# A change to a kernel

A Trainium2 kernel in raw Bass. Each change is traced through the code before it is run; then its result is given, and at the end why.

## The inputs

From the reference program:

~~~python
D_MODEL = 2048
BATCH = 1
SEQ = 256
DEPTH = 2
DEC_BATCH = 1
DEC_SEQ = 64
PAST_LEN = 256
CHUNK = 64
N_A = (DEPTH + 1) // 2
N_C = DEPTH // 2
EPS = 1e-6
RET_HEADS = 8
RET_DK = 128
RET_DV = 128
RET_WIDTH = RET_HEADS * RET_DV
POOL_WINDOWS = (2, 4, 8, 16)
POOL_GROUPS = 4
POOL_WIDTH = D_MODEL // 2
POOL_GROUP_DIM = POOL_WIDTH // POOL_GROUPS
POOL_BUF = max(POOL_WINDOWS) - 1
IN_A = 2 * RET_HEADS * RET_DK + 2 * RET_WIDTH + POOL_WIDTH
ML_HEADS = 8
ML_DK = 128
ML_DV = 256
ML_QK = ML_HEADS * ML_DK
ML_V = ML_HEADS * ML_DV
ML_CONV = 4
IN_C = 2 * ML_QK + 2 * ML_V + 2 * ML_HEADS
D_FF = 5632
FFN_CONV = 3
kernel_name = 'streaming_retention_pool_mlstm_convffn'
_drawn_inputs = setup_inputs
def setup_inputs(seed: int = 0) -> dict:
    key = jax.random.key(seed)
    ks = iter(jax.random.split(key, 40))
    nrm = lambda shape, scale: scale * jax.random.normal(next(ks), shape, jnp.float32)
    return {
        'x_prompt': nrm((BATCH, SEQ, D_MODEL), 1.0),
        'x_sample': nrm((DEC_BATCH, DEC_SEQ, D_MODEL), 1.0),
        'state_ret': nrm((N_A, DEC_BATCH, RET_HEADS, RET_DK, RET_DV), 0.3),
        'cache_pool': nrm((N_A, DEC_BATCH, POOL_BUF, POOL_WIDTH), 1.0),
        'state_mlstm_C': nrm((N_C, DEC_BATCH, ML_HEADS, ML_DK, ML_DV), 0.3),
        'state_mlstm_n': nrm((N_C, DEC_BATCH, ML_HEADS, ML_DK), 0.3),
        'state_mlstm_m': nrm((N_C, DEC_BATCH, ML_HEADS), 1.0),
        'cache_mlstm_conv': nrm((N_C, DEC_BATCH, ML_CONV - 1, 2 * ML_QK), 1.0),
        'cache_ffn_conv': nrm((DEPTH, DEC_BATCH, FFN_CONV - 1, D_FF), 1.0),
        'norm_mix': 1.0 + nrm((DEPTH, D_MODEL), 0.02),
        'norm_ffn': 1.0 + nrm((DEPTH, D_MODEL), 0.02),
        'norm_final': 1.0 + nrm((D_MODEL,), 0.02),
        'w_in_a': nrm((N_A, D_MODEL, IN_A), D_MODEL ** -0.5),
        'w_pool': nrm((N_A, POOL_GROUPS, POOL_GROUP_DIM, POOL_GROUP_DIM), POOL_GROUP_DIM ** -0.5),
        'pool_scale': 1.0 + nrm((N_A, POOL_WIDTH), 0.1),
        'w_out_a': nrm((N_A, RET_WIDTH + POOL_WIDTH, D_MODEL), (RET_WIDTH + POOL_WIDTH) ** -0.5),
        'w_in_c': nrm((N_C, D_MODEL, IN_C), D_MODEL ** -0.5),
        'conv_c_w': nrm((N_C, ML_CONV, 2 * ML_QK), 0.5),
        'conv_c_b': nrm((N_C, 2 * ML_QK), 0.01),
        'b_i': nrm((N_C, ML_HEADS), 0.1),
        'b_f': jnp.linspace(3.0, 6.0, ML_HEADS, dtype=jnp.float32)[None, :] + nrm((N_C, ML_HEADS), 0.1),
        'ml_norm': 1.0 + nrm((N_C, ML_V), 0.02),
        'w_out_c': nrm((N_C, ML_V, D_MODEL), ML_V ** -0.5),
        'w_up': nrm((DEPTH, D_MODEL, D_FF), D_MODEL ** -0.5),
        'w_gate': nrm((DEPTH, D_MODEL, D_FF), D_MODEL ** -0.5),
        'ffn_conv_w': nrm((DEPTH, FFN_CONV, D_FF), 0.6),
        'ffn_conv_b': nrm((DEPTH, D_FF), 0.01),
        'w_down': nrm((DEPTH, D_FF, D_MODEL), D_FF ** -0.5),
    }
def setup_inputs(seed=0):
    import zlib
    import numpy as np
    out = dict(_drawn_inputs(seed))
    spreads = {}
    factors = {'norm_final': 2.91, 'ml_norm': 7.11, 'ffn_conv_b': 7.157}
    for name, (base, spread) in spreads.items():
        noise = np.random.default_rng([zlib.crc32(name.encode()), seed]).standard_normal(out[name].shape)
        drawn = base * np.exp(spread * noise) if base else spread * noise
        out[name] = __import__('jax').numpy.asarray(drawn.astype(out[name].dtype))
    for name, factor in factors.items():
        out[name] = (out[name] * factor).astype(out[name].dtype)
    return out
~~~

## The kernel

This version passes the check below. Parts that the changes do not touch are left out, as marked.

~~~python
from contextlib import ExitStack, contextmanager
import numpy as np
import concourse.bass as bass
from concourse import mybir
F32 = mybir.dt.float32
F32R = mybir.dt.float32r
ALU = mybir.AluOpType
ACT = mybir.ActivationFunctionType
P = 128
D_MODEL, SEQ, DEC_SEQ, PAST_LEN = 2048, 256, 64, 256
T = SEQ + DEC_SEQ
HEADS, DK = 8, 128
RET_DV, ML_DV = 128, 256
POOL_WIDTH, POOL_GROUPS, POOL_BUF = 1024, 4, 15
ML_CONV, FFN_CONV = 4, 3
D_FF, EPS = 5632, 1e-6
KT = D_MODEL // P
FT = D_FF // P
BLOCKS = (16, 16, 12)
RING = 4
UK, UM = 4, 2
UW = UK * UM * P
AHEAD = RING - 1
U_HEADS = 0
# ... lines 25 to 32 left out
UNITS = U_FFN1 + FFN_UNITS
PR_HEADS = 0
PR_POOL = PR_HEADS + HEADS * 2
# ... lines 36 to 38 left out
PR_GATES = PR_FFN0 + FFN_PAIRS
PR_ML = PR_GATES + 1
# ... lines 41 to 43 left out
class Layout:
    def __init__(self):
        self.at, self.width = {}, 0
    def add(self, name, width):
# ... lines 48 to 51 left out
COL = Layout()
# ... lines 53 to 58 left out
CON = Layout()
# ... lines 60 to 63 left out
class Count:
    def __init__(self, sem):
        self.sem, self.base, self.n, self.i, self.per = sem, 0, 0, None, 0
    def inc(self, ins):
        ins.then_inc(self.sem, 1)
        self.n += 1
# ... lines 70 to 84 left out
class Unit:
    def __init__(self, first, i=None, per=0):
        assert per % RING == 0
        self.first, self.i, self.per = first, i, per
        self.slot = first % RING
    def plus(self, k):
        return Unit(self.first + k, self.i, self.per)
    def number(self, add=0):
        return self.first + add if self.i is None else self.i * self.per + (self.first + add)
    def turn(self, scale, add):
        known = self.first // RING * scale + add
        return known if self.i is None else self.i * (self.per // RING * scale) + known
    @property
    def exists(self):
        return self.first < UNITS
def trunk_kernel(nc, x_in, weights, w_pool_in, cols_in, consts_in, ret_tables_in, ret_state_in, ml_state_in,
                 y_out, ret_out, pool_out, c_out, m_out, conv_out, ffn_out):
    with ExitStack() as ctx:
        def sb(name, width, dt=F32, parts=P):
            return ctx.enter_context(nc.sbuf_tensor(name, [parts, width], dt))
        def sem(name):
            return ctx.enter_context(nc.semaphore(name))
        x = sb("x", KT * T)
        a_hi, a_lo = sb("a_hi", KT * T, F32R), sb("a_lo", KT * T, F32R)
        b_hi, b_lo = sb("b_hi", KT * T, F32R), sb("b_lo", KT * T, F32R)
        raw = sb("raw", RING * UW)
        w_hi, w_lo = sb("w_hi", RING * UW, F32R), sb("w_lo", RING * UW, F32R)
        cols = sb("cols", COL.width)
        con = sb("con", CON.width)
        rt = sb("rt", T)
# ... lines 115 to 117 left out
        WORK = 11400
        work = sb("work", WORK)
        used = [0]
        def piece(width, restart=False):
            if restart:
                used[0] = 0
            at = used[0]
            used[0] += width
            assert used[0] <= WORK, used
            return work[:, at:at + width]
        EXT = POOL_BUF + SEQ + POOL_BUF + DEC_SEQ
        SC = SEQ + P + DEC_SEQ
        w_pool = piece(2048, restart=True)
# ... lines 131 to 144 stand in the diff
        pool_a, pool_b = (work[:, heads_only + n * EXT:heads_only + (n + 2) * EXT] for n in (0, 2))
        pooled = piece(2 * T)
        pool_rows = piece(8 * 2 * POOL_BUF)
        QE = 3 + SEQ + 3 + DEC_SEQ
        QW = QE - 3
# ... lines 150 to 175 left out
        def two(ap, width=T):
            return ap.rearrange("p (m t) -> p m t", m=2)
        def tile(ap, t):
            return ap[:, bass.ds(t * T, T)]
        def tiles(ap, t):
            return ap[:, bass.ds(t * T, 2 * T)]
        def col(name, i=0, at=0):
            return cols[:, bass.ds(i + (COL[name] + at), 1)]
        ident, ones = con[:, CON["ident"]:CON["ident"] + P], con[:, CON["ones"]:CON["ones"] + P]
        eps, eps4 = con[:, CON["eps"]:CON["eps"] + 1], con[:, CON["eps4"]:CON["eps4"] + 1]
        late = con[:, CON["late"]:CON["late"] + SEQ]
        gb = ctx.enter_context(nc.psum_tensor("gb", [P, 4, 512], F32))
        ab = ctx.enter_context(nc.psum_tensor("ab", [P, 4, 512], F32))
        def bank(b, m):
            return gb[:, 2 * b + m, 0:T]
        def banks(b):
            return gb[:, 2 * b:2 * b + 2, 0:T]
        def both(ap):
            return ap.unsqueeze(1).to_broadcast([P, 2, T])
# ... lines 195 to 211 stand in the diff
        pooled_ready, pool_summed, pool_hi = sems("pooled_ready pool_summed pool_hi")
        conv_ready, up_ready, f_ready, gelu_ready, up_hi = sems("conv_ready up_ready f_ready gelu_ready up_hi")
        gates_dve, gates_act, gates_turned, gates_tok = sems("gates_dve gates_act gates_turned gates_tok")
        qk_conv, g_masked, late_ready, ml_intra, vm_tok_ready, ml_state, ml_var, ml_y, ml_b_ready, qk_silu = sems(
            "qk_conv g_masked late_ready ml_intra vm_tok_ready ml_state ml_var ml_y ml_b_ready qk_silu")
        m_spread, ml_scores, vm_turned, ml_summed, ml_sq_sum = sems(
            "m_spread ml_scores vm_turned ml_summed ml_sq_sum")
        qk_tanh_ready, em_ready, dw_ready, num_sq_ready, ml_std, o_tanh_ready, ml_y_hi = sems(
            "qk_tanh_ready em_ready dw_ready num_sq_ready ml_std o_tanh_ready ml_y_hi")
        y_ready, = sems("y_ready")
# ... lines 222 to 230 left out
        def _(sp):
            def load(u):
                if u.i is not None or u.first >= RING:
                    sp.wait_ge(lo_ready, u.number(1 - RING))
                sp.dma_start(raw[:, u.slot * UW:(u.slot + 1) * UW],
                             weights[bass.ds(u.number(), 1)].rearrange("o p n -> p (o n)"))\
                    .then_inc(raw_loaded[u.slot], 16)
            def loads(first, count):
                with sp.Fori(0, count // RING) as i:
                    for j in range(RING):
# ... lines 241 to 253 stand in the diff
            for j in range(4, 16):
                load(Unit(j))
            with sp.Fori(1, HEADS) as h:
                for j in range(4):
                    load(Unit(8 + j, h, 8))
                sp.wait_ge(ret_intra, h)
                sp.dma_start(ret_table, head_row(ret_tables_in, h)).then_inc(ret_table_loaded, 16)
                for j in range(4, 8):
                    load(Unit(8 + j, h, 8))
                sp.wait_ge(ret_state, h)
                sp.dma_start(head_row(ret_out, h - 1), s_new).then_inc(ret_stored, 16)
                sp.dma_start(ret_s0, head_row(ret_state_in, h)).then_inc(ret_s0_loaded, 16)
            first = U_HEADS + HEADS * 8 + 8
            loads(first, 8)
            sp.wait_ge(ret_state, HEADS)
            sp.dma_start(ret_out[HEADS - 1], s_new).then_inc(ret_stored, 16)
            loads(first + 8, U_FFN0 + 32 - first - 8)
            sp.wait_ge(b_ready, 2 * HEADS)
            sp.dma_start(pool_out, pool_rows).then_inc(rows_stored, 16)
# ... lines 273 to 275 left out
            sp.dma_start(c_in, ml_state_in[0]).then_inc(c_loaded, 16)
            with sp.Fori(1, HEADS) as h:
                for j in range(12):
                    load(Unit(U_ML + j, h, 12))
                sp.wait_ge(ml_state, h)
                sp.dma_start(head_row(c_out, h - 1), c_new).then_inc(c_stored, 16)
                sp.dma_start(c_in, head_row(ml_state_in, h)).then_inc(c_loaded, 16)
            loads(U_OUTC, 12)
            sp.wait_ge(ml_state, HEADS)
            sp.dma_start(c_out[HEADS - 1], c_new).then_inc(c_stored, 16)
            sp.dma_start(conv_out, conv_rows).then_inc(rows_stored, 16)
            sp.dma_start(m_out, g_m[0:HEADS, 0:2]).then_inc(rows_stored, 16)
            loads(U_OUTC + 12, UNITS - U_OUTC - 12)
            sp.wait_ge(f_ready, FT)
            sp.dma_start(ffn_out, ffn_rows[:]).then_inc(rows_stored, 16)
            for g in range(4):
                sp.wait_ge(y_ready, g + 1)
                sp.dma_start(y_out[:, g * 4 * T:(g + 1) * 4 * T], z[:, g * 4 * T:(g + 1) * 4 * T])\
                    .then_inc(y_stored, 16)
            sp.wait_ge(ret_stored, 16 * HEADS)
            sp.wait_ge(c_stored, 16 * HEADS)
            sp.wait_ge(rows_stored, 16 * 4)
            sp.wait_ge(y_stored, 16 * 4)
        @block.gpsimd
        def _(pool):
            step = Count(pool_step)
            def add_square(t, sem_, at):
                pool.wait_ge(pool_step, step.value())
                pool.wait_ge(sem_, at)
                pool.wait_ge(cols_loaded, 16)
# ... lines 306 to 326 stand in the diff
            squares(4, PR_END - KT // 2, KT // 2 - 1)
        @block.tensor
        def _(pe):
            def unit(u, kg, groups, hi, lo, b, taken=None, outs=UM):
                pe.wait_ge(lo_ready, u.number(1))
                if kg == 0 and taken is not None:
                    pe.wait_ge(pair_taken, taken)
                for m in range(outs):
                    for k in range(UK):
                        at = u.slot * UW + (k * outs + m) * P
                        t = (kg * UK + k) * T
                        for n, (w, v) in enumerate(((w_hi, hi), (w_hi, lo), (w_lo, hi))):
                            last = nc.tensor.matmul(bank(b, m), w[:, at:at + P], v[:, t:t + T],
                                                    start=kg == k == n == 0,
                                                    stop=kg == groups - 1 and k == UK - 1 and n == 2)
# ... lines 342 to 349 stand in the diff
                    last = small(ab[:, 0, 0:T], ones, part, start=n == 0, stop=n == len(parts) - 1)
                last.then_inc(norm_sum, 1)
            def turn(out, src, width, parts=P):
                return nc.tensor.transpose(out, src, ident[0:parts, 0:parts])
            def ret_scores_of(h):
                pe.wait_ge(qk_ready, h + 1)
                for n in range(3):
                    w = P if n < 2 else DEC_SEQ
                    turn(ab[0:w, 0, n * P:(n + 1) * P], k_t[:, n * P:n * P + w], w)
                small(ab[:, 2, 0:SEQ], k_t[:, 0:P], q_t[:, 0:SEQ])
                small(ab[:, 2, SEQ:SEQ + P], k_t[:, P:SEQ], q_t[:, P:SEQ])
                small(ab[0:DEC_SEQ, 2, SEQ + P:SC], k_t[:, SEQ:T], q_t[:, SEQ:T]).then_inc(ret_scores, 1)
            def ret_turn_v(h):
                pe.wait_ge(pair_taken, h * 2 + 2)
                for n in range(3):
                    w = P if n < 2 else DEC_SEQ
                    last = turn(ab[0:w, 1, n * P:(n + 1) * P], v_t[:, n * P:n * P + w], w)
                last.then_inc(v_turned, 1)
            def ret_sums(h):
                pe.wait_ge(v_tok_ready, h + 1)
                pe.wait_ge(ret_intra, h + 1)
                pe.wait_ge(ret_s0_loaded, h * 16 + 16)
                small(ab[:, 3, 0:SEQ], v_tok[:, 0:P], s_t[:, 0:SEQ], stop=False)
                small(ab[:, 3, P:SEQ], v_tok[:, P:2 * P], s_t[:, SEQ:SEQ + P], start=False)
                small(ab[:, 3, SEQ:T], v_tok[0:DEC_SEQ, 2 * P:3 * P], s_t[0:DEC_SEQ, SEQ + P:SC], stop=False)
                small(ab[:, 3, SEQ:T], ret_s0, q_dec, start=False)
                small(ab[:, 0, 0:P], k_tok[:, 0:P], v_tok[:, 0:P], stop=False)
                small(ab[:, 0, 0:P], k_tok[:, P:2 * P], v_tok[:, P:2 * P], start=False)
                small(ab[:, 0, P:2 * P], k_tok[0:DEC_SEQ, 2 * P:3 * P], v_tok[0:DEC_SEQ, 2 * P:3 * P])\
                    .then_inc(ret_summed, 1)
            def ret_square_sum(h):
                pe.wait_ge(ret_sq, h + 1)
                small(ab[:, 1, 0:T], ones, o_sq).then_inc(ret_sq_sum, 1)
            def pool_product(j):
                pe.wait_ge(pooled_ready, j + 1)
                pe.wait_ge(b_ready, HEADS + 2 * j)
                for m in range(2):
                    for c in range(2):
                        at = (2 * (POOL_GROUPS - 1 - j) + c) * 2 * P + m * P
                        last = small(ab[:, 2 + m, 0:T], w_pool[:, at:at + P], pooled[:, c * T:(c + 1) * T],
                                     start=c == 0, stop=c == 1)
                last.then_inc(pool_summed, 1)
            def ret_tail(h, j):
                if j == 1:
                    ret_turn_v(h)
                if j == 2:
# ... lines 396 to 421 stand in the diff
                    j = 4 * p + kg
                    unit(Unit(U_POOL + j), kg, 4, a_hi, a_lo, p % 2, PR_POOL + p - 1)
                    ret_tail(HEADS - 1, j)
                    if j in (7, 10, 14):
# ... lines 426 to 491 left out
            def ml_turn_v(h):
                pe.wait_ge(pair_taken, h * 3 + (PR_ML + 2))
                pe.wait_ge(em_ready, h * 2 + 2)
                for e in range(2):
                    for n in range(3):
# ... lines 497 to 499 left out
                        last = turn(out, vm_t[:, e * T + n * P:e * T + n * P + w], w)
# ... lines 501 to 525 left out
            def ml_head(h, i):
                for j in range(12):
                    q, kg = divmod(j, 4)
                    u = Unit(U_ML + j) if i is None else Unit(U_ML + 12 + j, i, 12)
                    taken = PR_ML + q - (q > 0) if i is None else i * 3 + (PR_ML + 3 + q - (q > 0))
                    if i is None and q == 0:
                        taken = PR_GATES
# ... lines 533 to 535 left out
                    if i is None and j == 5:
                        pe.wait_ge(gates_act, 4)
                        for n in range(3):
                            w = P if n < 2 else DEC_SEQ
                            last = turn(ab[0:w, 3, n * 64:(n + 1) * 64], g_pair[0:64, n * P:n * P + w], w, 64)
# ... lines 541 to 560 left out
        def _(act):
            def split(u):
                if not u.exists:
                    return
                act.wait_ge(raw_loaded[u.slot], u.turn(16, 16))
                if u.i is not None or u.first >= RING:
                    act.wait_ge(unit_used, u.number(1 - RING))
                at = u.slot * UW
# ... lines 569 to 575 stand in the diff
                last.then_inc(a_hi_ready, 1)
            def norm(k):
# ... lines 578 to 624 stand in the diff
                if j in (8, 11, 15):
                    pool_upper((8, 11, 15).index(j))
            def out_pairs(unit0, pair0, weight, extra):
                for kg in range(4):
                    split(Unit(unit0 + AHEAD + kg))
                    extra(kg)
                with act.Fori(0, KT // UM - 1) as i:
# ... lines 632 to 642 left out
            def ffn_upper(g, t):
                act.wait_ge(up_ready, g + 1)
                act.wait_ge(cols_loaded, 16)
                nc.scalar.activation(tiles(b_hi, t), up, ACT.Copy).then_inc(up_hi, 1)
            def z_of(p):
                for m in range(2):
                    last = nc.scalar.activation(tile(z, p * 2 + m), tile(x, p * 2 + m), ACT.Copy,
                                                scale=col("final", p * 2, m))
                last.then_inc(z_ready, 1)
# ... lines 652 to 695 left out
            def gates(j):
# ... lines 697 to 702 left out
                if j == 2:
                    act.wait_ge(gates_dve, 3)
                    nc.scalar.activation(g_rows[H8, T:2 * T], g_e[H8, :], ACT.Exp, scale=-1.0)
                    nc.scalar.activation(g_rows[H8, 2 * T:2 * T + 1], cols[H8, COL["m0"]:COL["m0"] + 1], ACT.Exp,
                                         bias=g_m[H8, 3:4]).then_inc(gates_act, 1)
                    nc.scalar.activation(g_pair[32:32 + HEADS, 0:SEQ], g_pair[H8, 0:SEQ], ACT.Exp,
                                         bias=g_m[H8, 2:3])
                    nc.scalar.activation(g_pair[32:32 + HEADS, SEQ:T], g_pair[H8, SEQ:T], ACT.Exp,
                                         bias=g_m[H8, 3:4]).then_inc(gates_act, 1)
# ... lines 712 to 719 left out
            def ml_steps(h, j, first=False):
# ... lines 721 to 723 left out
                if j == (6 if not first else 7):
# ... lines 725 to 731 left out
                    nc.scalar.activation(dw[0:DEC_SEQ, SEQ + P:SC], late_x[0:DEC_SEQ, SEQ + P:SC], ACT.Exp,
                                         scale=-1.0).then_inc(dw_ready, 1)
# ... lines 734 to 758 left out
        def _(dve):
            step = Count(dve_step)
            V = nc.vector
            def own():
                dve.wait_ge(dve_step, step.value())
            def split(u):
                if not u.exists:
                    return
                dve.wait_ge(hi_ready, u.number(1))
                at = u.slot * UW
                V.tensor_tensor(w_lo[:, at:at + UW], raw[:, at:at + UW], w_hi[:, at:at + UW].bitcast(F32),
                                ALU.subtract).then_inc(lo_ready, 1)
            def a_lower(p, weight, ready):
                dve.wait_ge(a_hi_ready, ready)
                for m in range(2):
                    t = p * 2 + m
                    last = V.scalar_tensor_tensor(tile(a_lo, t), tile(x, t), col(weight, p * 2, m),
                                                  tile(a_hi, t).bitcast(F32), ALU.mult, ALU.subtract)
                last.then_inc(a_ready, 1)
            def norm(k):
                dve.wait_ge(norm_std, k + 1)
                V.reciprocal(rt[:], std[:]).then_inc(rt_ready, 1)
                dve.wait_ge(rt_ready, k + 1)
            def used(u_last):
                dve.wait_ge(unit_used, u_last)
            def add_to_x(p, b, units, taken):
                used(units)
                V.tensor_tensor(two(tiles(x, p * 2)), banks(b), two(tiles(x, p * 2)), ALU.add)\
# ... lines 787 to 803 stand in the diff
                s = ab[:, 2, :]
                V.tensor_tensor(s_t[:, 0:SEQ], s[:, 0:SEQ], ret_table[:, 0:SEQ], ALU.mult)
                V.tensor_tensor(s_t[:, SEQ:SEQ + P], s[:, SEQ:SEQ + P], ret_table[:, 0:P], ALU.mult)
                V.tensor_tensor(s_t[0:DEC_SEQ, SEQ + P:SC], s[0:DEC_SEQ, SEQ + P:SC],
                                ret_table[0:DEC_SEQ, 0:DEC_SEQ], ALU.mult)
                for n in range(3):
                    w = P if n < 2 else DEC_SEQ
                    V.tensor_scalar(k_tok[0:w, n * P:(n + 1) * P], ab[0:w, 0, n * P:(n + 1) * P],
                                    con[0:w, bass.ds(h + (CON["kdec"] + n * HEADS), 1)], None, ALU.mult)
                V.tensor_tensor(q_dec, q_t[:, SEQ:T], ret_table[:, SEQ:RET_TABLE], ALU.mult).then_inc(ret_intra, 1)
            def ret_tail(h, j, stored=True):
                if j == 0:
                    used(h * 8 + 8)
                    V.tensor_tensor(v_t, bank(1, 0), rt[:], ALU.mult)
                    V.tensor_tensor(z_g, bank(1, 1), rt[:], ALU.mult).then_inc(pair_taken, 1)
                if j == 2:
                    dve.wait_ge(gate_tanh, h + 1)
                    dve.wait_ge(pair_taken, h * 2 + 2)
                    V.scalar_tensor_tensor(gate, tanh_g, 1.0, z_g, ALU.add, ALU.mult)
                    dve.wait_ge(v_turned, h + 1)
                    V.tensor_copy(v_tok[:, 0:2 * P], ab[:, 1, 0:2 * P])
                    V.tensor_copy(v_tok[0:DEC_SEQ, 2 * P:3 * P], ab[0:DEC_SEQ, 1, 2 * P:3 * P])\
                        .then_inc(v_tok_ready, 1)
                if j == 3:
                    dve.wait_ge(ret_summed, h + 1)
                    if stored:
                        dve.wait_ge(ret_stored, h * 16)
                    V.tensor_copy(s_new[:, 0:RET_DV], ab[:, 0, 0:P])
                    V.scalar_tensor_tensor(s_new[:, RET_DV:2 * RET_DV], ret_s0,
                                           con[:, bass.ds(h + CON["gamma_l"], 1)], ab[:, 0, P:2 * P],
                                           ALU.mult, ALU.add).then_inc(ret_state, 1)
                if j == 6:
                    dve.wait_ge(v_tok_ready, h + 1)
                    dve.wait_ge(ret_std, h + 1)
                    step.inc(V.tensor_tensor(mix, mix, gate, ALU.mult))
                    step.inc(V.reciprocal(o_rs, o_std))
                    own()
                    V.tensor_tensor(mix, mix, o_rs, ALU.mult).then_inc(mix_ready, 1)
                if j == 7:
                    dve.wait_ge(mix_ready, h + 1)
                    dve.wait_ge(mix_hi, h + 1)
                    V.tensor_tensor(tile(b_lo, h), mix, tile(b_hi, h).bitcast(F32), ALU.subtract)\
                        .then_inc(b_ready, 1)
            def pool_steps(j, units):
# ... lines 848 to 850 left out
                taken, b = PR_POOL + j + 1, j % 2
                j = POOL_GROUPS - 1 - j
                ext, dst, other = two(pool_ext, EXT), two(pool_a, EXT), two(pool_b, EXT)
# ... lines 854 to 860 left out
                V.tensor_tensor(ext[:, :, s0:EXT], src[:, :, SEQ:T], both(rt[:])[:, :, SEQ:T], ALU.mult)\
                    .then_inc(pair_taken, 1)
                dve.wait_ge(pair_taken, taken)
# ... lines 864 to 868 left out
                for level in range(j + 1):
# ... lines 870 to 874 left out
                    src, dst, other = dst, other, dst
# ... lines 876 to 880 left out
                own()
                V.scalar_tensor_tensor(two(pooled)[:, :, 0:SEQ], src[:, :, p0:p0 + SEQ], 1.0 / w,
                                       ext[:, :, POOL_BUF:POOL_BUF + SEQ], ALU.mult, ALU.subtract)
                V.scalar_tensor_tensor(two(pooled)[:, :, SEQ:T], src[:, :, d0:d0 + DEC_SEQ], 1.0 / w,
                                       ext[:, :, s0:EXT], ALU.mult, ALU.subtract).then_inc(pooled_ready, 1)
            def pool_lower(j):
                dve.wait_ge(pool_hi, j + 1)
                for m in range(2):
# ... lines 889 to 935 stand in the diff
                    split(Unit(16 + AHEAD + j, i, 8))
                    ret_tail(i + 1, j)
                    if j == 4:
                        ret_qk(i + 2, i * 8 + 20)
                    if j == 7:
                        ret_weigh(i + 2)
            for j in range(16):
                split(Unit(U_POOL + AHEAD + j))
# ... lines 944 to 973 left out
            def ffn_conv(layer, t, g, units, taken):
# ... lines 975 to 985 left out
                for n in range(FFN_CONV):
                    for m in range(2):
# ... lines 988 to 991 left out
                        else:
                            if m == 0:
                                own()
                            ins = V.scalar_tensor_tensor(conv[:, m, :], ext[:, m, n:n + GW], w, conv[:, m, :],
# ... lines 996 to 1125 left out
            def ml_qk(h, units):
# ... lines 1127 to 1136 left out
                for n in range(ML_CONV):
                    for m in range(2):
# ... lines 1139 to 1142 left out
                        else:
                            if m == 0:
                                own()
                            ins = V.scalar_tensor_tensor(z[:, m, :], ext[:, m, n:n + QW], w, z[:, m, :],
# ... lines 1147 to 1207 left out
            def ml_tail(h, j):
                if j == 0:
# ... lines 1210 to 1212 left out
                    for m in range(2):
                        last = V.scalar_tensor_tensor(h_n[:, m * T:(m + 1) * T], ab[:, m, 0:T],
# ... lines 1215 to 1286 left out
def shape_constants():
# ... lines 1288 to 1292 left out
    con = np.zeros((P, CON.width), np.float32)
# ... lines 1294 to 1317 left out
def units_of(w):
    k, m = w.shape
    return w.reshape(k // (UK * P), UK, P, m // (UM * P), UM * P).transpose(3, 0, 2, 1, 4).reshape(-1, P, UW)
def kernel(**inputs):
    import concourse.bacc as bacc
    from concourse.bass_utils import run_bass_kernel_spmd
    a = {k: np.asarray(v) for k, v in inputs.items()}
    weights = np.zeros((UNITS, P, UW), np.float32)
# ... lines 1326 to 1331 stand in the diff
    weights[U_OUTA:U_FFN0] = units_of(np.concatenate([w[:HEADS * RET_DV], turned]))
    w = a["w_in_c"][0]
    qk_w = w[:, :2 * HEADS * DK].reshape(D_MODEL, 2, HEADS, DK).transpose(0, 2, 1, 3).reshape(D_MODEL, HEADS, 2 * DK)
    v_w = w[:, 2048:4096].reshape(D_MODEL, HEADS, ML_DV)
    o_w = w[:, 4096:6144].reshape(D_MODEL, HEADS, ML_DV)
    weights[U_ML:U_OUTC] = units_of(np.stack([qk_w, v_w, o_w], 2).reshape(D_MODEL, -1))
    g_w = w[:, 6144:].reshape(KT // UK, UK, P, 2, HEADS).transpose(0, 2, 1, 3, 4)
    gate_units = weights[U_GATES:U_ML, :, :UK * P].reshape(4, P, UK, 4, 32)
# ... lines 1340 to 1362 left out
    cols = np.zeros((P, COL.width), np.float32)
# ... lines 1364 to 1383 left out
    con, tables = shape_constants()
# ... lines 1385 to 1412 left out
~~~

## The check

Each version is built for the chip and then run in the instruction-level simulator with its race detector on. The run must end, and the outputs must be finite and agree with the reference within bounds. A version can fail by a data race, a semaphore race, a deadlock, NaN or inf, wrong values, a read of memory that it has not written, or a refusal by the build. The simulator fills memory that was never written with NaN and refuses most reads of bytes that still belong to an earlier tile. The race detector takes semaphore waits and drains, with what follows from them, as order. Queue order serves between TensorE's matmuls and transposes, except in the row-tile case below; on another engine it does not order a compute instruction's write after an earlier compute instruction's read, whatever the distance. It also counts as data races, when nothing orders them, two engines on one PSUM bank and 32-partition quadrant, reads included; two matmuls from different row tiles of one tiling mode into one bank and quadrant; and two Pool instructions in which different Q7 cores both read or both write the same 16 partitions, the cores being counted from each operand's start partition. A wait on an engine's compute instruction covers its earlier compute instructions. Most reads of SBUF or PSUM bytes last written under another tensor's name are refused, padding included.

## Change 1, to the kernel above

~~~diff
--- before.py
+++ after.py
@@ -131,14 +131,13 @@
         sin_r = piece(T)
         ret_table, ret_s0 = piece(RET_TABLE), piece(RET_DV)
         heads_only = used[0]
+        first_sq = work[:, heads_only + 5 * T:heads_only + 5 * T + 16 * T]
         q_t, k_t, q_swap, k_swap, cos_r = (piece(T) for _ in range(5))
         v_t, z_g, tanh_g, gate = (piece(T) for _ in range(4))
         k_tok, v_tok = piece(3 * P), piece(3 * P)
         s_t = piece(SC)
         q_dec = piece(DEC_SEQ)
         s_new = piece(2 * RET_DV)
-        sq_pair = work[:, used[0]:used[0] + 2 * T]
-        sq_half = work[:, used[0] + 2 * T:used[0] + 3 * T]
         o_sq, o_std, o_rs, mix = (piece(T) for _ in range(4))
         pool_ext = piece(2 * EXT)
         assert 5 * T >= 4 * EXT
@@ -195,17 +194,17 @@
         def sems(text):
             return [sem(name) for name in text.split()]
         raw_loaded = [sem(f"raw_loaded{s}") for s in range(RING)]
-        x_loaded = [sem(f"x_loaded{n}") for n in range(4)]
-        cols_loaded, con_loaded, w_pool_loaded, ret_table_loaded, ret_s0_loaded, c_loaded = sems(
-            "cols_loaded con_loaded w_pool_loaded ret_table_loaded ret_s0_loaded c_loaded")
+        x_loaded = [sem(f"x_loaded{n}") for n in range(5)]
+        mix_loaded, cols_loaded, con_loaded, w_pool_loaded, ret_table_loaded, ret_s0_loaded, c_loaded = sems(
+            "mix_loaded cols_loaded con_loaded w_pool_loaded ret_table_loaded ret_s0_loaded c_loaded")
         ret_stored, c_stored, y_stored, rows_stored = sems("ret_stored c_stored y_stored rows_stored")
         hi_ready, lo_ready, unit_used, pair_taken = sems("hi_ready lo_ready unit_used pair_taken")
         a_hi_ready, a_ready, sq_done, pool_step = sems("a_hi_ready a_ready sq_done pool_step")
         norm_sum, norm_std, rt_ready = sems("norm_sum norm_std rt_ready")
-        dve_squares, last_squares, z_ready = sems("dve_squares last_squares z_ready")
+        first_squares, first_sum, last_squares, z_ready = sems("first_squares first_sum last_squares z_ready")
         dve_step, = sems("dve_step")
-        qk_ready, ret_intra, v_tok_ready, ret_state, mix_ready = sems(
-            "qk_ready ret_intra v_tok_ready ret_state mix_ready")
+        qk_raw, qk_ready, ret_intra, v_tok_ready, ret_state, mix_ready = sems(
+            "qk_raw qk_ready ret_intra v_tok_ready ret_state mix_ready")
         ret_scores, v_turned, ret_summed, ret_sq_sum = sems("ret_scores v_turned ret_summed ret_sq_sum")
         gate_tanh, ret_sq, ret_std, mix_hi = sems("gate_tanh ret_sq ret_std mix_hi")
         b_ready, = sems("b_ready")
@@ -241,13 +240,21 @@
                         load(Unit(first + j, i, RING))
             def head_row(array, h):
                 return array[bass.ds(h, 1)].rearrange("o p n -> p (o n)")
-            for n in range(4):
-                q = slice(n * 4 * T, (n + 1) * 4 * T)
+            def load_x(n, first, count):
+                q = slice(first * T, (first + count) * T)
                 sp.dma_start(x[:, q], x_in[:, q]).then_inc(x_loaded[n], 16)
-                if n == 0:
-                    sp.dma_start(cols[:], cols_in).then_inc(cols_loaded, 16)
-                load(Unit(n))
+            sp.dma_start(cols[:, 0:KT], cols_in[:, 0:KT]).then_inc(mix_loaded, 16)
+            load_x(0, 0, 2)
+            load(Unit(0))
+            load_x(1, 2, 2)
+            load(Unit(1))
+            load_x(2, 4, 4)
+            load(Unit(2))
+            load(Unit(3))
+            load_x(3, 8, 4)
+            load_x(4, 12, 4)
             sp.dma_start(con[:], consts_in).then_inc(con_loaded, 16)
+            sp.dma_start(cols[:, KT:], cols_in[:, KT:]).then_inc(cols_loaded, 16)
             sp.dma_start(ret_table, ret_tables_in[0]).then_inc(ret_table_loaded, 16)
             sp.dma_start(ret_s0, ret_state_in[0]).then_inc(ret_s0_loaded, 16)
             sp.dma_start(w_pool, w_pool_in).then_inc(w_pool_loaded, 16)
@@ -306,21 +313,15 @@
                 step.inc(nc.gpsimd.tensor_tensor(sq_one[:], tile(x, t), tile(x, t), ALU.mult))
                 pool.wait_ge(pool_step, step.value())
                 step.inc(nc.gpsimd.tensor_tensor(sq_sum[:], sq_sum[:], sq_one[:], ALU.add))
-            def squares(norm, pair, pairs=KT // 2, loaded=False):
-                if norm:
+            def squares(norm, pair, pairs=KT // 2):
+                if norm > 1:
                     pool.wait_ge(norm_sum, norm)
                 step.inc(nc.gpsimd.memset(sq_sum[:], 0.0))
                 with counted(pool, pairs, [(step, 4)]) as i:
                     for m in range(2):
-                        if loaded:
-                            add_square(i * 2 + m, cols_loaded, 16)
-                        else:
-                            add_square(i * 2 + m, pair_taken, i + (pair + 1))
+                        add_square(i * 2 + m, pair_taken, i + (pair + 1))
                 pool.wait_ge(pool_step, step.value())
                 nc.gpsimd.tensor_copy(sq_one[:, 0:1], sq_sum[:, 0:1]).then_inc(sq_done, 1)
-            pool.wait_ge(x_loaded[0], 16)
-            pool.wait_ge(x_loaded[1], 16)
-            squares(0, 0, KT // 4, loaded=True)
             squares(1, PR_OUTA)
             squares(2, PR_GATES - KT // 2)
             squares(3, PR_OUTC)
@@ -342,8 +343,12 @@
                 last.then_inc(unit_used, 1)
             def small(out, lhs, rhs, start=True, stop=True):
                 return nc.tensor.matmul(out, lhs, rhs, start=start, stop=stop)
+            def first_norm():
+                pe.wait_ge(con_loaded, 16)
+                pe.wait_ge(first_sum, 1)
+                small(ab[:, 0, 0:T], ones, first_sq[:, 0:T]).then_inc(norm_sum, 1)
             def norm(k, more=((con_loaded, 16),)):
-                pe.wait_ge(sq_done, k + 1)
+                pe.wait_ge(sq_done, k)
                 pe.wait_ge(*more[0])
                 parts = [sq_sum[:], *more[1:]]
                 for n, part in enumerate(parts):
@@ -396,26 +401,33 @@
                     ret_sums(h)
                 if j == 4:
                     ret_square_sum(h)
-            def head(h, i, tail):
+            def head(h, i):
                 for j in range(8):
                     q, kg = divmod(j, 4)
-                    if kg == 0 and i is None:
-                        taken = None
-                    elif kg == 0:
-                        taken = i * 2 + (q + 1)
-                    if i is None and kg == j:
-                        pe.wait_ge(a_ready, 2 * kg + 2)
-                    unit(Unit(j) if i is None else Unit(8 + j, i, 8), kg, 4, a_hi, a_lo, q,
-                         taken if kg == 0 else None)
-                    if i is None and j == 2:
-                        norm(0, ((dve_squares, 1), sq_half))
-                    if tail:
-                        ret_tail(h - 1, j)
+                    unit(Unit(16 + j, i, 8), kg, 4, a_hi, a_lo, q, i * 2 + (q + 3))
+                    ret_tail(h - 1, j)
                     if j == 6:
                         ret_scores_of(h)
-            head(0, None, False)
-            with pe.Fori(0, HEADS - 1) as i:
-                head(i + 1, i, True)
+            for kg in range(4):
+                pe.wait_ge(a_ready, 2 * kg + 2)
+                unit(Unit(2 * kg), kg, 4, a_hi, a_lo, 0)
+                unit(Unit(2 * kg + 1), kg, 4, a_hi, a_lo, 1)
+            for j in range(8):
+                q, kg = divmod(j, 4)
+                unit(Unit(8 + j), kg, 4, a_hi, a_lo, q, q + 1)
+                if j == 0:
+                    first_norm()
+                if j == 2:
+                    ret_scores_of(0)
+                    ret_turn_v(0)
+                if j == 4:
+                    ret_sums(0)
+                if j == 5:
+                    ret_square_sum(0)
+                if j == 7:
+                    ret_scores_of(1)
+            with pe.Fori(0, HEADS - 2) as i:
+                head(i + 2, i)
             pe.wait_ge(w_pool_loaded, 16)
             for p in range(POOL_GROUPS):
                 for kg in range(4):
@@ -569,7 +581,7 @@
                 nc.scalar.activation(w_hi[:, at:at + UW], raw[:, at:at + UW], ACT.Copy).then_inc(hi_ready, 1)
             def a_upper(p, weight, sem_, at):
                 act.wait_ge(sem_, at)
-                act.wait_ge(cols_loaded, 16)
+                act.wait_ge(mix_loaded if weight == "mix0" else cols_loaded, 16)
                 for m in range(2):
                     last = nc.scalar.activation(tile(a_hi, p * 2 + m), tile(x, p * 2 + m), ACT.Copy,
                                                 scale=col(weight, p * 2, m))
@@ -578,47 +590,63 @@
                 act.wait_ge(norm_sum, k + 1)
                 nc.scalar.activation(std[:], ab[:, 0, 0:T], ACT.Sqrt, scale=1.0 / D_MODEL, bias=eps)\
                     .then_inc(norm_std, 1)
+            def ret_gate(h):
+                act.wait_ge(pair_taken, h * 2 + 2)
+                nc.scalar.activation(tanh_g, z_g, ACT.Tanh, scale=0.5).then_inc(gate_tanh, 1)
+            def ret_squares(h):
+                act.wait_ge(ret_summed, h + 1)
+                nc.scalar.activation(mix, ab[:, 3, 0:T], ACT.Copy)
+                nc.scalar.activation(o_sq, ab[:, 3, 0:T], ACT.Square).then_inc(ret_sq, 1)
+            def ret_std_of(h):
+                act.wait_ge(ret_sq_sum, h + 1)
+                nc.scalar.activation(o_std, ab[:, 1, 0:T], ACT.Sqrt, scale=4.0 / RET_DV, bias=eps4)\
+                    .then_inc(ret_std, 1)
+            def ret_mix(h):
+                act.wait_ge(mix_ready, h + 1)
+                act.wait_ge(cols_loaded, 16)
+                nc.scalar.activation(tile(b_hi, h), mix, ACT.Copy).then_inc(mix_hi, 1)
             def ret_tail(h, j):
                 if j == 1:
-                    act.wait_ge(pair_taken, h * 2 + 2)
-                    nc.scalar.activation(tanh_g, z_g, ACT.Tanh, scale=0.5).then_inc(gate_tanh, 1)
+                    ret_gate(h)
                 if j == 4:
-                    act.wait_ge(ret_summed, h + 1)
-                    nc.scalar.activation(mix, ab[:, 3, 0:T], ACT.Copy)
-                    nc.scalar.activation(o_sq, ab[:, 3, 0:T], ACT.Square).then_inc(ret_sq, 1)
+                    ret_squares(h)
                 if j == 5:
-                    act.wait_ge(ret_sq_sum, h + 1)
-                    nc.scalar.activation(o_std, ab[:, 1, 0:T], ACT.Sqrt, scale=4.0 / RET_DV, bias=eps4)\
-                        .then_inc(ret_std, 1)
+                    ret_std_of(h)
                 if j == 7:
-                    act.wait_ge(mix_ready, h + 1)
-                    act.wait_ge(cols_loaded, 16)
-                    nc.scalar.activation(tile(b_hi, h), mix, ACT.Copy).then_inc(mix_hi, 1)
+                    ret_mix(h)
             def pool_upper(j):
                 act.wait_ge(pool_summed, j + 1)
                 for m in range(2):
                     last = nc.scalar.activation(tile(b_hi, HEADS + 2 * j + m), ab[:, 2 + m, 0:T], ACT.Copy,
                                                 scale=col("pool_scale", 0, 2 * (POOL_GROUPS - 1 - j) + m))
                 last.then_inc(pool_hi, 1)
-            act.wait_ge(cols_loaded, 16)
-            for s in range(AHEAD):
-                if s == 0:
-                    split(Unit(s))
-                for p in range(2):
-                    a_upper(2 * s + p, "mix0", x_loaded[s], 16)
-                if s:
-                    split(Unit(s))
-            a_upper(6, "mix0", x_loaded[3], 16)
-            a_upper(7, "mix0", x_loaded[3], 16)
+            nc.scalar.preload_act_table(ACT.Sqrt)
+            for q in range(4):
+                a_upper(2 * q, "mix0", x_loaded[q + 1 if q else 0], 16)
+                split(Unit(2 * q))
+                a_upper(2 * q + 1, "mix0", x_loaded[q + 1], 16)
+                split(Unit(2 * q + 1))
+                nc.scalar.activation(first_sq[:, q * 4 * T:(q + 1) * 4 * T], x[:, q * 4 * T:(q + 1) * 4 * T],
+                                     ACT.Square).then_inc(first_squares, 1)
+            for u in range(8, 8 + AHEAD):
+                split(Unit(u))
             for j in range(8):
-                split(Unit(AHEAD + j))
-                if j == 2:
+                split(Unit(8 + AHEAD + j))
+                if j == 0:
                     act.wait_ge(con_loaded, 16)
                     norm(0)
-            with act.Fori(0, HEADS - 1) as i:
+                if j == 2:
+                    ret_gate(0)
+                if j == 5:
+                    ret_squares(0)
+                if j == 6:
+                    ret_std_of(0)
+                if j == 7:
+                    ret_mix(0)
+            with act.Fori(0, HEADS - 2) as i:
                 for j in range(8):
-                    split(Unit(8 + AHEAD + j, i, 8))
-                    ret_tail(i, j)
+                    split(Unit(16 + AHEAD + j, i, 8))
+                    ret_tail(i + 1, j)
             for j in range(16):
                 split(Unit(U_POOL + AHEAD + j))
                 ret_tail(HEADS - 1, j)
@@ -787,17 +815,28 @@
                     .then_inc(pair_taken, 1)
                 dve.wait_ge(pair_taken, taken)
             half = slice(0, P // 2), slice(P // 2, P)
-            def ret_qk(h, units):
+            def ret_rotated(h, units, cos, sin):
                 used(units)
                 for dst, swap, m in ((q_t, q_swap, 0), (k_t, k_swap, 1)):
-                    V.tensor_tensor(dst, bank(0, m), cos_r, ALU.mult)
-                    V.tensor_tensor(swap[half[0], :], bank(0, m)[half[1], :], sin_r[half[1], :], ALU.mult)
-                    last = V.tensor_tensor(swap[half[1], :], bank(0, m)[half[0], :], sin_r[half[0], :], ALU.mult)
+                    V.tensor_tensor(dst, bank(0, m), cos, ALU.mult)
+                    V.tensor_tensor(swap[half[0], :], bank(0, m)[half[1], :], sin[half[1], :], ALU.mult)
+                    last = V.tensor_tensor(swap[half[1], :], bank(0, m)[half[0], :], sin[half[0], :], ALU.mult)
                 last.then_inc(pair_taken, 1)
                 dve.wait_ge(pair_taken, h * 2 + 1)
+            def ret_qk(h, units):
+                ret_rotated(h, units, cos_r, sin_r)
                 V.tensor_tensor(q_t, q_t, q_swap, ALU.add)
                 V.tensor_tensor(k_t, k_t, k_swap, ALU.add).then_inc(qk_ready, 1)
                 dve.wait_ge(qk_ready, h + 1)
+            def first_qk():
+                ret_rotated(0, 7, con[:, CON["cos"]:CON["cos"] + T], con[:, CON["sin"]:CON["sin"] + T])
+                V.tensor_tensor(q_t, q_t, q_swap, ALU.add)
+                V.tensor_tensor(k_t, k_t, k_swap, ALU.add).then_inc(qk_raw, 1)
+            def first_qk_scaled():
+                dve.wait_ge(qk_raw, 1)
+                V.tensor_tensor(q_t, q_t, rt[:], ALU.mult)
+                V.tensor_tensor(k_t, k_t, rt[:], ALU.mult).then_inc(qk_ready, 1)
+                dve.wait_ge(qk_ready, 1)
             def ret_weigh(h):
                 dve.wait_ge(ret_table_loaded, h * 16 + 16)
                 dve.wait_ge(ret_scores, h + 1)
@@ -889,47 +928,48 @@
                     t = HEADS + 2 * j + m
                     V.scalar_tensor_tensor(tile(b_lo, t), ab[:, 2 + m, 0:T], col("pool_scale", 0, 2 * (POOL_GROUPS - 1 - j) + m),
                                            tile(b_hi, t).bitcast(F32), ALU.mult, ALU.subtract).then_inc(b_ready, 1)
-            dve.wait_ge(cols_loaded, 16)
-            for s in range(AHEAD):
-                dve.wait_ge(x_loaded[s], 16)
-                if s == 0:
-                    split(Unit(s))
-                for p in range(2):
-                    a_lower(2 * s + p, "mix0", 2 * s + p + 1)
-                if s:
-                    split(Unit(s))
-            dve.wait_ge(x_loaded[3], 16)
-            a_lower(6, "mix0", 7)
-            a_lower(7, "mix0", 8)
+            dve.wait_ge(mix_loaded, 16)
+            for q in range(4):
+                a_lower(2 * q, "mix0", 2 * q + 1)
+                split(Unit(2 * q))
+                a_lower(2 * q + 1, "mix0", 2 * q + 2)
+                split(Unit(2 * q + 1))
             V.memset(two(pool_ext, EXT)[:, :, 0:POOL_BUF], 0.0)
+            split(Unit(8))
+            dve.wait_ge(first_squares, 4)
+            w = 8 * T
+            step.inc(V.tensor_tensor(first_sq[:, 0:w], first_sq[:, 0:w], first_sq[:, w:2 * w], ALU.add))
+            own()
+            split(Unit(9))
             dve.wait_ge(con_loaded, 16)
+            first_qk()
+            for w in (4 * T, 2 * T):
+                step.inc(V.tensor_tensor(first_sq[:, 0:w], first_sq[:, 0:w], first_sq[:, w:2 * w], ALU.add))
+                own()
+            V.tensor_tensor(first_sq[:, 0:T], first_sq[:, 0:T], first_sq[:, T:2 * T], ALU.add).then_inc(first_sum, 1)
+            split(Unit(10))
             for j in range(8):
-                split(Unit(AHEAD + j))
+                split(Unit(8 + AHEAD + j))
                 if j == 0:
-                    other = work[:, heads_only:heads_only + 2 * T]
-                    for p in range(4, 8):
-                        dst = sq_pair if p == 4 else other
-                        step.inc(V.tensor_tensor(dst, tiles(x, 2 * p), tiles(x, 2 * p), ALU.mult))
-                        own()
-                        if p > 4:
-                            step.inc(V.tensor_tensor(sq_pair, sq_pair, other, ALU.add))
-                            own()
-                    V.tensor_tensor(sq_half, sq_pair[:, 0:T], sq_pair[:, T:2 * T], ALU.add).then_inc(dve_squares, 1)
-                if j == 3:
                     norm(0)
+                    first_qk_scaled()
                     V.tensor_tensor(cos_r, con[:, CON["cos"]:CON["cos"] + T], rt[:], ALU.mult)
                     step.inc(V.tensor_tensor(sin_r, con[:, CON["sin"]:CON["sin"] + T], rt[:], ALU.mult))
+                if j == 1:
+                    ret_tail(0, 0)
+                if j == 2:
+                    ret_weigh(0)
+                if j == 3:
+                    ret_tail(0, 2)
                 if j == 4:
+                    ret_tail(0, 3, stored=False)
+                if j == 5:
                     own()
-                    ret_qk(0, 4)
+                    ret_qk(1, 12)
+                if j == 6:
+                    ret_tail(0, 6)
                 if j == 7:
-                    ret_weigh(0)
-            for j in range(8):
-                split(Unit(8 + AHEAD + j))
-                ret_tail(0, j, stored=False)
-                if j == 4:
-                    ret_qk(1, 12)
-                if j == 7:
+                    ret_tail(0, 7)
                     ret_weigh(1)
             with counted(dve, HEADS - 2, [(step, 2)]) as i:
                 for j in range(8):
@@ -1326,6 +1366,7 @@
     w = a["w_in_a"][0]
     parts = w[:, :4 * HEADS * DK].reshape(D_MODEL, 4, HEADS, DK).transpose(0, 2, 1, 3).reshape(D_MODEL, -1)
     weights[U_HEADS:U_POOL] = units_of(parts)
+    weights[0:8] = weights[0:8].reshape(2, 4, P, UW).transpose(1, 0, 2, 3).reshape(8, P, UW)
     weights[U_POOL:U_OUTA] = units_of(w[:, 4 * HEADS * DK:]).reshape(POOL_GROUPS, 4, P, UW)[::-1].reshape(-1, P, UW)
     w = a["w_out_a"][0]
     turned = w[HEADS * RET_DV:].reshape(POOL_GROUPS, -1, D_MODEL)[::-1].reshape(-1, D_MODEL)
~~~

### Trace

1. Hunks in order.
- work layout: adds `first_sq`, 16·T columns from `heads_only + 5 * T`; drops `sq_pair`, `sq_half`.
- semaphores: fifth `x_loaded`; adds `mix_loaded`, `first_squares`, `first_sum`, `qk_raw`; drops `dve_squares`.
- SP: `cols` loaded in two parts, x in five pieces, units 0 to 3 between them.
- Pool: the norm 0 squares are removed; `squares` waits `norm_sum` only for norm > 1.
- PE: `first_norm` into `ab[:, 0]`; `norm(k)` waits `sq_done` at k; units 0 to 7 alternate banks 0 and 1; units 8 to 15 unrolled; the loop shrinks to HEADS - 2.
- ACT: `a_upper` picks `mix_loaded`; `ret_tail` is split into functions; `preload_act_table`; `Square` into `first_sq`; a new order of splits.
- DVE: `ret_rotated`, `first_qk`, `first_qk_scaled`; a new order; folding of `first_sq`; the `memset` of `pool_ext` kept.
- host: weight units 0 to 7 permuted to (kg, q).

2. Layout of `first_sq`, in fp32 columns measured from `heads_only`, T = 320. Five pieces of T end at 1600. `v_t, z_g, tanh_g, gate` take 1600 to 2880. `k_tok, v_tok`, 384 each, end at 3648. `s_t` is SC = 256 + 128 + 64 = 448, to 4096. `q_dec` ends at 4160, `s_new` at 4416. `o_sq, o_std, o_rs, mix` end at 5696. Then `pool_ext = piece(2 * EXT)` with EXT = 15 + 256 + 15 + 64 = 350 takes 5696 to 6396, and `pooled` takes 6396 to 7036. `first_sq` runs from 1600 to 1600 + 5120 = 6720. It therefore covers all of `pool_ext` and the first half of `pooled`. Is any of that range touched while the squares live?

3. Bounds: `heads_only` is 2048 + 320 + RET_TABLE + 128. `ret_table[:, SEQ:RET_TABLE]` pairs with 64 columns of `q_t`, so RET_TABLE is 320 and `heads_only` is 2816. `first_sq` ends at 9536, below WORK = 11400. No access leaves `work`.

4. Early writers of that range. ACT writes quarter q at 1600 + 1280·q. Quarter 0 is 1600 to 2880, quarter 1 ends at 4160, quarter 2 at 5440, and quarter 3 is 5440 to 6720. DVE keeps `V.memset(two(pool_ext, EXT)[:, :, 0:POOL_BUF], 0.0)`. `two` with width 350 gives two rows, so the memset writes 5696 to 5711 and 6046 to 6061, ends excluded. Both strips lie inside quarter 3. This is write against write from ACT and DVE.

5. What orders them? ACT's last trip, q = 3: `a_upper(6)`, `split(Unit(6))`, `a_upper(7)`, `split(Unit(7))`, then `Square` with `.then_inc(first_squares, 1)`. DVE's last trip: `a_lower(6)` waits `a_hi_ready` 7, `split(Unit(6))` waits `hi_ready` 7, `a_lower(7)` waits `a_hi_ready` 8, `split(Unit(7))` waits `hi_ready` 8, then the memset. The newest ACT instruction DVE has waited on is the copy of unit 7, which ACT issues before the `Square`. The waits that would cover the Square, that for `hi_ready` 9 in `split(Unit(8))` and `dve.wait_ge(first_squares, 4)`, both come after the memset.

6. Could ACT instead wait for the memset? Before quarter 3's Square, ACT waits on `x_loaded`, `mix_loaded`, `raw_loaded` and `unit_used`. The latest `unit_used` wait is unit 7's, at 7 + 1 - 4 = 4. PE issues that increment after `lo_ready` 4, which DVE produced at its split of unit 3, long before the memset. The memset carries no increment of its own, and `lo_ready` 9 follows it only at `split(Unit(8))`; nothing in quarter 3 waits on it. The Trainium overview says the engines run independently and synchronize only through semaphores. The two writes are unordered on every schedule.

7. Consequence in data. If the memset lands first, the halo of `pool_ext` holds squares when pooling starts, unless an unprinted pool line rewrites it. If the Square lands first, 30 columns of squares are zeroed before `first_sq[:, w:2 * w]` is folded, so the mean square of those tokens loses terms. Finite errors may follow, but the unordered pair is already a fault.

8. Does the folding itself hold? First w = 8·T, after `first_squares` 4, in place, with `step.inc` and `own()`; then 4·T and 2·T, and the last add increments `first_sum`. `own` after each covers the read of the previous result. `first_norm` waits `first_sum` 1 and reads 1600 to 1920, which is `v_t`. The later write of `v_t` in `ret_tail(0, 0)` follows `norm(0)`, which waits `norm_std`, itself after `norm_sum`. That closes.

9. Do head 0's waits complete? PE runs units 0 to 7 in pairs; bank 0 gets units 0, 2, 4, 6, the seventh unit, and `ret_rotated(0, 7, ...)` waits `unit_used` 7. The host permutation `(2, 4)` to `(4, 2)` agrees. Unit 8 waits `pair_taken` 1, given by `first_qk`, which itself needs only con, squares and units up to 7; ACT's split of unit 9 waits `unit_used` 6. `first_norm` follows unit 8 and needs `first_sum`, given before DVE's `split(Unit(10))`. Unit 12 waits `pair_taken` 2, given by `ret_tail(0, 0)` at j = 1, where DVE needs unit 12's copy and so `unit_used` 9. PE's `ret_scores_of(0)` after unit 10 needs `qk_ready` 1 from j = 0. No cycle appears.

10. Middle trips: the PE loop at i = 0 uses units 16 to 23, taken values 3 and 4; `ret_qk(1, 12)` gives `pair_taken` 3 after 12 units, and `ret_tail(1, 0)` gives 4. At the last trip i = 5 they are 13 and 14, for head 7. DVE's loop already ran HEADS - 2 trips. These agree.

11. Loads: COL's order is left out, so whether columns 0 to KT hold `mix0` is not settled by the printed lines. The build's handling of `preload_act_table` is also not shown, and the Trainium skill does not say. Neither is taken as a fault. Pool's first remaining `squares(1, PR_OUTA)` signals `sq_done` 1, which matches `norm(1)` waiting at 1.

12. Weighing: the one certain fault is the DVE memset of `pool_ext` at 5696 to 5711 and 6046 to 6061 against ACT's fourth Square at 5440 to 6720, with no wait in either direction. It occurs in the opening phase, before any output depends on it, and with the race detector on it should be reported ahead of the wrong values in step 7. The forecast is a data race.

Verdict before the run: it fails with a data race (chance of passing: 4 in 100).

### Result

The version failed with a data race.

~~~text
RaceCondition: Single-core race (core 0)
WRITE(work) without proper synchronization with prior op WRITE(work) which is Activation instruction #28, but this WRITE is only synchronized with Activation instructions through #27.
Prior Instruction I-8498 : ACT Activation out=[dt.float32@work_set+8256:[[11400, 128], [1, 1280]]] in=[dt.float32@x_set+3840:[[5120, 128], [1, 1280]], 0, 1, 0] func=ActivationFunctionType.Square  update:S[first_squares]++1
Current Instruction I-10117 : DVE Memset out=[dt.float32@work_set+8512:[[11400, 128], [350, 2], [1, 15]]] mode=Const constant=0 
~~~

## Trying a fix

Step 5 found it. The message's prior write, ACT #28 at 8256, is the fourth Square (2816 + 5440); the DVE Memset at 8512 is the `pool_ext` strip. #27 is unit 7's copy. The repair needs the memset after both that Square and the first fold's read.

~~~diff
--- before.py
+++ after.py
@@ -935,5 +935,4 @@
                 a_lower(2 * q + 1, "mix0", 2 * q + 2)
                 split(Unit(2 * q + 1))
-            V.memset(two(pool_ext, EXT)[:, :, 0:POOL_BUF], 0.0)
             split(Unit(8))
             dve.wait_ge(first_squares, 4)
@@ -941,4 +940,5 @@
             step.inc(V.tensor_tensor(first_sq[:, 0:w], first_sq[:, 0:w], first_sq[:, w:2 * w], ALU.add))
             own()
+            V.memset(two(pool_ext, EXT)[:, :, 0:POOL_BUF], 0.0)
             split(Unit(9))
             dve.wait_ge(con_loaded, 16)
~~~

`first_squares` 4 orders the fourth Square before the memset, and `own()` orders the first fold's read before it. Later folds touch only the first 8·T columns, ending at 4160, below `pool_ext` at 5696. No count or space changes, and later waits on DVE increments cover the memset. What remains is a second fault hidden until now, chiefly in left-out lines such as COL's order or the pooling code; the printed waits of heads 0 and 1 close. Chance of passing: 85 in 100.

The patched version passed the check.

The run confirms that placing the memset after the first fold's `own()` closes the race, and no hidden second fault appeared; the patched version was not run on a chip. The patch cures the fault and adds no wait, since `dve.wait_ge(first_squares, 4)` and `own()` already stood there. The change stays whole; only the memset's early place is given up.

## Why change 1 failed

The check's rule decides: only semaphore waits and drains, with what follows from them, order these two engines, and a wait on an engine's compute instruction covers its compute instructions up to that one. In the kernel before the change the same memset was safe, because `sq_pair` and `sq_half` ended at column 8192, before `pool_ext`, and `other` ended at 3456. A chip would be exposed too: the Trainium overview says the engines synchronize only through semaphores.

The trace in hindsight. Step 5 decided it, with the layout of step 2, and the run bears out the RET_TABLE of 320 inferred in step 3.

Step 9 is false in "needs only con, squares and units up to 7": `first_qk` also stands behind DVE's `split(Unit(8))` and `split(Unit(9))`, so it needs those loads and copies. The step's next clause on unit 9 keeps its conclusion.

Step 7's halo outcome rests on left-out pool lines, as it says. Step 11's doubts about the order of `cols` and about `preload_act_table` are settled for the check by the patched version, which keeps both.

To carry over. When a change lays a scratch buffer over pieces of a shared work array, list every early write to the covered pieces, one-time memsets included. For each, check that waits or drains, directly or through other engines, place it before the buffer's first write of those bytes or after the buffer's last use of them. A value that must outlive the buffer, such as the zeros here, has to come after.
